# Moving the load and hi/lo split of w_in from the projection stage into the modulation stage, with narrower w_ada chunks and the bias summed in place

A Trainium2 kernel in raw Bass, reviewed for correctness before it was run.

## The reference

~~~python
import math
import jax, jax.numpy as jnp
from jax import lax
import numpy as np
D_MODEL = 1024
BATCH = 1
SEQ = 256
DEPTH = 1
DEC_BATCH = 1
DEC_SEQ = 2048
PAST_LEN = 128
N_ATTN_HEADS = 4
QK_DIM = 64
V_DIM = 2 * QK_DIM
ATTN_WIDTH = N_ATTN_HEADS * V_DIM
QK_WIDTH = N_ATTN_HEADS * 2 * QK_DIM
N_FOURIER_GROUPS = 4
FOURIER_GROUP_DIM = 128
FOURIER_WIDTH = N_FOURIER_GROUPS * FOURIER_GROUP_DIM
MIX_WIDTH = ATTN_WIDTH + FOURIER_WIDTH
IN_WIDTH = 2 * QK_WIDTH + ATTN_WIDTH + FOURIER_WIDTH
D_FF = -(-8 * D_MODEL // (3 * 256)) * 256
ROPE_THETA = 10000.0
Q_BLOCK = 128
LN_EPS = 1e-5
ALPHA = (2 * DEPTH) ** 0.25
BETA = (8 * DEPTH) ** -0.25
N_MOD = 6
kernel_name = 'hymba_fnet_diffattn_deepnorm_encoder'
def _layer_norm(x):
    xf = x.astype(jnp.float32)
    mu = xf.mean(-1, keepdims=True)
    var = jnp.square(xf - mu).mean(-1, keepdims=True)
    return ((xf - mu) * lax.rsqrt(var + LN_EPS)).astype(x.dtype)
def _rms_norm(x):
    xf = x.astype(jnp.float32)
    return (xf * lax.rsqrt(jnp.mean(xf * xf, -1, keepdims=True) + LN_EPS)).astype(x.dtype)
def _rope_tables(seq):
    inv = ROPE_THETA ** (-jnp.arange(0, QK_DIM, 2, dtype=jnp.float32) / QK_DIM)
    ang = jnp.arange(seq, dtype=jnp.float32)[:, None] * inv[None, :]
    return jnp.cos(ang), jnp.sin(ang)
def _apply_rope(x, cos, sin):
    c = cos[None, :, None, None, :]
    s = sin[None, :, None, None, :]
    x1, x2 = jnp.split(x.astype(jnp.float32), 2, axis=-1)
    return jnp.concatenate([x1 * c - x2 * s, x2 * c + x1 * s], axis=-1).astype(x.dtype)
def _diff_attention(q, k, v, lam):
    b, s = q.shape[0], q.shape[1]
    nb = s // Q_BLOCK
    scale = QK_DIM ** -0.5
    qb = q.reshape(b, nb, Q_BLOCK, N_ATTN_HEADS, 2, QK_DIM).transpose(1, 0, 2, 3, 4, 5)
    def block(qi):
        sc = jnp.einsum('bqhcd,bkhcd->bhcqk', qi, k, preferred_element_type=jnp.float32) * scale
        p = jax.nn.softmax(sc, axis=-1)
        w = p[:, :, 0] - lam * p[:, :, 1]
        return jnp.einsum('bhqk,bkhd->bqhd', w.astype(v.dtype), v)
    o = lax.map(block, qb)
    return o.transpose(1, 0, 2, 3, 4).reshape(b, s, N_ATTN_HEADS, V_DIM)
def _fourier_mix(u, w_f):
    b, s, _ = u.shape
    ug = u.reshape(b, s, N_FOURIER_GROUPS, FOURIER_GROUP_DIM).astype(jnp.float32)
    f = jnp.fft.fft2(ug, axes=(1, 3), norm='ortho').real.astype(u.dtype)
    return jnp.einsum('bsgc,gcd->bsgd', f, w_f).reshape(b, s, FOURIER_WIDTH)
def _layer(x, c, l, w_ada, b_ada, w_in, lambda_q1, lambda_k1, lambda_q2, lambda_k2, subln_g,
           w_fourier, w_out, ln1_g, ln1_b, w_gate, w_up, w_down, ln2_g, ln2_b):
    b, s, _ = x.shape
    lambda_init = 0.8 - 0.6 * math.exp(-0.3 * l)
    mod = jnp.einsum('bd,de->be', jax.nn.silu(c), w_ada[l]) + b_ada[l]
    sh1, sc1, g1, sh2, sc2, g2 = jnp.split(mod[:, None, :], N_MOD, axis=-1)
    h = _layer_norm(x) * (1 + sc1) + sh1
    proj = jnp.einsum('bsd,de->bse', h, w_in[l])
    q, k, v, u = jnp.split(proj, [QK_WIDTH, 2 * QK_WIDTH, 2 * QK_WIDTH + ATTN_WIDTH], axis=-1)
    cos, sin = _rope_tables(s)
    q = _apply_rope(q.reshape(b, s, N_ATTN_HEADS, 2, QK_DIM), cos, sin)
    k = _apply_rope(k.reshape(b, s, N_ATTN_HEADS, 2, QK_DIM), cos, sin)
    v = v.reshape(b, s, N_ATTN_HEADS, V_DIM)
    lam = (jnp.exp(jnp.sum(lambda_q1[l].astype(jnp.float32) * lambda_k1[l].astype(jnp.float32)))
           - jnp.exp(jnp.sum(lambda_q2[l].astype(jnp.float32) * lambda_k2[l].astype(jnp.float32)))
           + lambda_init)
    o = _diff_attention(q, k, v, lam)
    o = _rms_norm(o) * subln_g[l] * (1 - lambda_init)
    f = _fourier_mix(u, w_fourier[l])
    mixed = jnp.concatenate([o.reshape(b, s, ATTN_WIDTH), f], axis=-1)
    mix_out = jnp.einsum('bse,ed->bsd', mixed, w_out[l])
    x = _layer_norm(ALPHA * x + (1 + g1) * mix_out) * ln1_g[l] + ln1_b[l]
    h = _layer_norm(x) * (1 + sc2) + sh2
    a = jax.nn.silu(jnp.einsum('bsd,df->bsf', h, w_gate[l])) * jnp.einsum('bsd,df->bsf', h, w_up[l])
    ffn = jnp.einsum('bsf,fd->bsd', a, w_down[l])
    x = _layer_norm(ALPHA * x + (1 + g2) * ffn) * ln2_g[l] + ln2_b[l]
    return x
def setup_inputs(seed: int = 0) -> dict:
    key = jax.random.key(seed)
    ks = jax.random.split(key, 24)
    nrm = lambda k, shape, s: jax.random.normal(k, shape, jnp.float32) * s
    w_in = nrm(ks[4], (DEPTH, D_MODEL, IN_WIDTH), D_MODEL ** -0.5)
    v_scale = jnp.concatenate([jnp.ones((2 * QK_WIDTH,), jnp.float32),
                               jnp.full((ATTN_WIDTH,), BETA, jnp.float32),
                               jnp.ones((FOURIER_WIDTH,), jnp.float32)])
    w_in = w_in * v_scale
    return {
        'x_prompt': nrm(ks[0], (BATCH, SEQ, D_MODEL), 1.0),
        'x_sample': nrm(ks[1], (DEC_BATCH, DEC_SEQ, D_MODEL), 1.0),
        'c_prompt': nrm(ks[2], (BATCH, D_MODEL), 1.0),
        'c_sample': nrm(ks[3], (DEC_BATCH, D_MODEL), 1.0),
        'w_ada': nrm(ks[5], (DEPTH, D_MODEL, N_MOD * D_MODEL), 0.1 * D_MODEL ** -0.5),
        'b_ada': nrm(ks[6], (DEPTH, N_MOD * D_MODEL), 0.01),
        'w_in': w_in,
        'lambda_q1': nrm(ks[7], (DEPTH, QK_DIM), 0.1),
        'lambda_k1': nrm(ks[8], (DEPTH, QK_DIM), 0.1),
        'lambda_q2': nrm(ks[9], (DEPTH, QK_DIM), 0.1),
        'lambda_k2': nrm(ks[10], (DEPTH, QK_DIM), 0.1),
        'subln_g': 1.0 + nrm(ks[11], (DEPTH, V_DIM), 0.02),
        'w_fourier': nrm(ks[12], (DEPTH, N_FOURIER_GROUPS, FOURIER_GROUP_DIM, FOURIER_GROUP_DIM), FOURIER_GROUP_DIM ** -0.5),
        'w_out': nrm(ks[13], (DEPTH, MIX_WIDTH, D_MODEL), BETA * MIX_WIDTH ** -0.5),
        'ln1_g': 1.0 + nrm(ks[14], (DEPTH, D_MODEL), 0.02),
        'ln1_b': nrm(ks[15], (DEPTH, D_MODEL), 0.02),
        'w_gate': nrm(ks[16], (DEPTH, D_MODEL, D_FF), BETA * D_MODEL ** -0.5),
        'w_up': nrm(ks[17], (DEPTH, D_MODEL, D_FF), BETA * D_MODEL ** -0.5),
        'w_down': nrm(ks[18], (DEPTH, D_FF, D_MODEL), BETA * D_FF ** -0.5),
        'ln2_g': 1.0 + nrm(ks[19], (DEPTH, D_MODEL), 0.02),
        'ln2_b': nrm(ks[20], (DEPTH, D_MODEL), 0.02),
    }
def reference(x_prompt, x_sample, c_prompt, c_sample, w_ada, b_ada, w_in, lambda_q1, lambda_k1,
              lambda_q2, lambda_k2, subln_g, w_fourier, w_out, ln1_g, ln1_b, w_gate, w_up, w_down,
              ln2_g, ln2_b):
    y_prompt = x_prompt
    y_sample = x_sample
    for l in range(DEPTH):
        y_prompt = _layer(y_prompt, c_prompt, l, w_ada, b_ada, w_in, lambda_q1, lambda_k1, lambda_q2,
                          lambda_k2, subln_g, w_fourier, w_out, ln1_g, ln1_b, w_gate, w_up, w_down,
                          ln2_g, ln2_b)
        y_sample = _layer(y_sample, c_sample, l, w_ada, b_ada, w_in, lambda_q1, lambda_k1, lambda_q2,
                          lambda_k2, subln_g, w_fourier, w_out, ln1_g, ln1_b, w_gate, w_up, w_down,
                          ln2_g, ln2_b)
    return (y_prompt, y_sample)
_drawn_inputs = setup_inputs
def setup_inputs(seed=0):
    import zlib
    import numpy as np
    out = dict(_drawn_inputs(seed))
    spreads = {}
    factors = {'lambda_q1': 31.712,
     'lambda_k1': 49.64,
     'lambda_q2': 24.467,
     'lambda_k2': 38.392,
     'subln_g': 61.69,
     'ln1_g': 23.651,
     'ln1_b': 23.459,
     'ln2_g': 23.545,
     'ln2_b': 24.214,
     'w_gate': 4.852,
     'w_up': 4.733,
     'w_down': 4.731}
    for name, (base, spread) in spreads.items():
        noise = np.random.default_rng([zlib.crc32(name.encode()), seed]).standard_normal(out[name].shape)
        drawn = base * np.exp(spread * noise) if base else spread * noise
        out[name] = __import__('jax').numpy.asarray(drawn.astype(out[name].dtype))
    for name, factor in factors.items():
        out[name] = (out[name] * factor).astype(out[name].dtype)
    return out
~~~

## The kernel before

This version passed the check below.

Parts that the change does not touch are left out, as marked.

~~~python
from contextlib import ExitStack
import concourse.bass as bass
from concourse import mybir
F32 = mybir.dt.float32
F32R = mybir.dt.float32r
ALU = mybir.AluOpType
ACT = mybir.ActivationFunctionType
AX_X = mybir.AxisListType.X
P = 128
D = 1024
KD = D // P
PROMPT, SAMPLE = 256, 2048
PT, ST = PROMPT // P, SAMPLE // P
NT = PT + ST
HEADS, QK, MAPS = 4, 64, 2
GROUPS = 4
WIDTH = 2048
MOD = 6 * D
FF = 2816
FT = FF // P
EPS = 1e-5
F32_MAX = 3.4028234663852886e38
ALPHA = 2 ** 0.25
LAMBDA_INIT = 0.8 - 0.6
BLOCK_TILES = 6
SH1, SC1, G1, SH2, SC2, G2 = range(6)
class Scope:
# ... lines 28 to 31 left out
    def sb(self, name, shape, dt=F32):
        return self.ctx.enter_context(self.nc.sbuf_tensor(f"{self.tag}_{name}", shape, dt))
    def ps(self, name, shape, dt=F32):
        return self.ctx.enter_context(self.nc.psum_tensor(f"{self.tag}_{name}", shape, dt))
    def sem(self, name):
        self.sems.append(self.nc.alloc_semaphore(f"{self.tag}_{name}"))
# ... lines 38 to 81 left out
    v.tensor_scalar(bits, n, 127.0, 2.0 ** 23, ALU.add, ALU.mult)
    dve.drain()
    v.tensor_scalar(q, r, 1.9875691500e-4, None, ALU.mult)
    dve.drain()
    for c in (1.3981999507e-3, 8.3334519073e-3, 4.1665795894e-2, 1.6666665459e-1, 5.0000001201e-1, 1.0):
        v.scalar_tensor_tensor(q, q, c, r, ALU.add, ALU.mult)
        dve.drain()
    v.scalar_tensor_tensor(out, q, 1.0, bits.bitcast(F32), ALU.add, ALU.mult)
    dve.drain()
def modulation(nc, keep, cT, w_ada, b_ada, mod_rows, lam_in):
    with ExitStack() as ctx:
        s = Scope(nc, ctx, "mod")
        RING, HALF, NCH = 4, MOD // 2, MOD // 2 // 512
        wa = s.sb("wa", [P, RING, HALF])
        c_in = s.sb("c_in", [P, KD, 2])
        c_silu = s.sb("c_silu", [P, KD, 2])
        bias = s.sb("bias", [2, MOD])
        rows = s.sb("rows", [2, MOD])
        lam_v = s.sb("lam_v", [1, 4, QK])
        lam_p = s.sb("lam_p", [1, 2, QK])
        lam_s = s.sb("lam_s", [1, 8])
        exp_work = s.sb("exp_work", [1, 4, 2])
        exp_bits = s.sb("exp_bits", [1, 2], mybir.dt.int32)
        acc = s.ps("acc", [2, NCH, 512])
        cols = s.ps("cols", [P, 32, 2])
        lamb = s.ps("lamb", [P, 512])
        in_landed, c_landed, silu_done = s.sem("in_landed"), s.sem("c_landed"), s.sem("silu_done")
        w_landed = [s.sem(f"w_landed{i}") for i in range(RING)]
        w_used, rows_done = s.sem("w_used"), s.sem("rows_done")
        cols_done = s.sem("cols_done")
        lam_diff, lamb_done, stored = s.sem("lam_diff"), s.sem("lamb_done"), s.sem("stored")
        dve_step, kept = s.sem("dve_step"), s.sem("kept")
        chunks = [(h, k) for h in range(2) for k in range(KD)]
        block = ctx.enter_context(nc.Block())
        @block.sync
        def _(sp):
            sp.dma_start(c_in[:], cT).then_inc(c_landed, 16)
            for i, (h, k) in enumerate(chunks):
                if i >= RING:
                    sp.wait_ge(w_used, i - RING + 1)
                sp.dma_start(wa[:, i % RING, :],
                             w_ada[k * P:(k + 1) * P, h * HALF:(h + 1) * HALF]).then_inc(w_landed[i % RING], 16)
                if i == 0:
                    for r in range(2):
                        sp.dma_start(bias[r:r + 1, :], b_ada).then_inc(in_landed, 16)
                    sp.dma_start(lam_v[:], lam_in).then_inc(in_landed, 16)
                    sp.dma_start(keep["ident"][:], keep["ident_in"]).then_inc(in_landed, 16)
                    sp.dma_start(keep["subln"][:], keep["subln_in"]).then_inc(in_landed, 16)
            sp.wait_ge(rows_done, 2 * NCH)
            sp.dma_start(mod_rows, rows[:]).then_inc(stored, 16)
            sp.wait_ge(stored, 16)
        @block.scalar
        def _(act):
            act.wait_ge(c_landed, 16)
            nc.scalar.activation(c_silu[:], c_in[:], ACT.Silu).then_inc(silu_done, 1)
        @block.tensor
        def _(pe):
            pe.wait_ge(silu_done, 1)
            for i, (h, k) in enumerate(chunks):
                pe.wait_ge(w_landed[i % RING], 16 * (i // RING + 1))
                if k == 0 and h:
                    pe.wait_ge(rows_done, NCH * h)
                for n in range(NCH):
                    m = nc.tensor.matmul(acc[:, n, :], c_silu[:, k, :], wa[:, i % RING, n * 512:(n + 1) * 512],
                                         start=(k == 0), stop=(k == KD - 1))
                m.then_inc(w_used, 1)
            pe.wait_ge(in_landed, 16 * 5)
            pe.wait_ge(lam_diff, 1)
            pe.wait_ge(kept, 1)
            nc.tensor.matmul(lamb[:, 0:1], keep["ones"][0:1, :], lam_s[:, 5:6], start=True, stop=True).then_inc(lamb_done, 1)
            pe.wait_ge(rows_done, 2 * NCH)
            for n in range(32):
                part = (SH1, SC1, SH2, SC2)[n // KD] * D + (n % KD) * P
# ... lines 155 to 157 left out
        def _(dve):
            chain = Chain(dve)
            nc.vector.memset(keep["ones"][:], 1.0).then_inc(kept, 1)
            nc.vector.memset(keep["minus_half"][:], -0.5)
            dve.wait_ge(in_landed, 16 * 5)
            chain.step(nc.vector.tensor_tensor(lam_p[:], lam_v[:, 0:2, :], lam_v[:, 2:4, :], ALU.mult))
            chain.wait()
            nc.vector.tensor_reduce(lam_s[:, 0:2], lam_p[:], AX_X, ALU.add)
            chain.wait()
            exponential(nc, dve, lam_s[:, 2:4], lam_s[:, 0:2], exp_work, exp_bits[:])
            chain.step(nc.vector.tensor_tensor(lam_s[:, 4:5], lam_s[:, 3:4], lam_s[:, 2:3], ALU.subtract))
            chain.wait()
            nc.vector.tensor_scalar(lam_s[:, 5:6], lam_s[:, 4:5], -LAMBDA_INIT, None, ALU.add).then_inc(lam_diff, 1)
            for h in range(2):
                dve.wait_ge(w_used, KD * (h + 1))
                for n in range(NCH):
                    col = slice(h * HALF + n * 512, h * HALF + (n + 1) * 512)
                    nc.vector.tensor_tensor(rows[:, col], acc[:, n, :], bias[:, col], ALU.add).then_inc(rows_done, 1)
            dve.wait_ge(lamb_done, 1)
            chain.step(nc.vector.tensor_copy(keep["neg_lam"][:, 0:1], lamb[:, 0:1]))
            chain.wait()
            chain.step(nc.vector.tensor_scalar(keep["neg_lam"][:, 1:2], keep["neg_lam"][:, 0:1], -1.0, None, ALU.mult))
            chain.wait()
            chain.step(nc.vector.tensor_scalar(keep["neg_lam"][:, 2:3], keep["neg_lam"][:, 0:1],
                                               keep["neg_lam"][:, 1:2], 1.0, ALU.max, ALU.max))
            chain.wait()
            nc.vector.reciprocal(keep["lam_scale"][:], keep["neg_lam"][:, 2:3])
            nc.vector.tensor_scalar(keep["subln_g"][:], keep["subln"][:], 1.0 - LAMBDA_INIT, None, ALU.mult)
            dve.wait_ge(cols_done, 1)
            for n in range(4):
                add = 1.0 if n % 2 else 0.0
                nc.vector.tensor_scalar(keep["mod"][:, n * KD:(n + 1) * KD, :], cols[:, n * KD:(n + 1) * KD, :],
                                        add, None, ALU.add)
def project(nc, keep, x, w_in, rope, q_d, k_d, v_d, u_d):
    with ExitStack() as ctx:
        s = Scope(nc, ctx, "proj")
        w_hi = s.sb("w_hi", [P, KD, WIDTH], F32R)
        w_lo = s.sb("w_lo", [P, KD, WIDTH], F32R)
        w_raw = s.sb("w_raw", [P, 2, WIDTH])
        x_in = s.sb("x_in", [P, 2, D])
        x_n = s.sb("x_n", [P, 2, D])
        h_raw = s.sb("h_raw", [P, KD, P])
        h_hi = s.sb("h_hi", [P, 2, KD, P], F32R)
        h_lo = s.sb("h_lo", [P, 2, KD, P], F32R)
        rot = s.sb("rot", [P, 2, 2, QK])
        turned = s.sb("turned", [P, 2, 2, 512])
        out = s.sb("out", [P, 1, WIDTH])
        stats = s.sb("stats", [P, 2, 2, 6])
        mv = s.sb("mv", [P, 2, 4])
        tp = s.ps("tp", [P, KD, P])
        acc = s.ps("acc", [P, 4, 512])
        qk_tp = s.ps("qk_tp", [P, 2, HEADS, P])
        qk_cols = s.sb("qk_cols", [P, 2, HEADS, P])
        qk_tp_done, qk_copied, qk_stored = s.sem("qk_tp_done"), s.sem("qk_copied"), s.sem("qk_stored")
        x_landed = [s.sem("x_landed0"), s.sem("x_landed1")]
        rot_landed = [s.sem("rot_landed0"), s.sem("rot_landed1")]
        w_landed = [s.sem("w_landed0"), s.sem("w_landed1")]
        w_hi_done, w_lo_done = s.sem("w_hi_done"), s.sem("w_lo_done")
        dve_step, var_done, rstd_done = s.sem("dve_step"), s.sem("var_done"), s.sem("rstd_done")
        xn_done, tp_done, h_done = s.sem("xn_done"), s.sem("tp_done"), s.sem("h_done")
        hhi_done, hlo_done = s.sem("hhi_done"), s.sem("hlo_done")
        chunk_done = [s.sem(f"chunk{c}_done") for c in range(4)]
        turned_done, qk_out, vu_out = s.sem("turned_done"), s.sem("qk_out"), s.sem("vu_out")
        stored = s.sem("stored")
        block = ctx.enter_context(nc.Block())
        def by_head(dram, t):
            if isinstance(t, int) and t < PT:
# ... lines 225 to 227 left out
        def _(sp):
# ... lines 229 to 231 left out
                sp.dma_start(x_in[:, slot, :], x[t]).then_inc(x_landed[slot], 16)
            def load_rot(t, slot):
                if at(t, 2):
                    sp.wait_ge(turned_done, 2 * (t - 1))
                sp.dma_start(rot[:, slot, :, :], rope[t]).then_inc(rot_landed[slot], 16)
            load(0, 0)
            load(1, 1)
            load_rot(0, 0)
            load_rot(1, 1)
            for k in range(KD):
                if k >= 2:
                    sp.wait_ge(w_lo_done, k - 1)
                sp.dma_start(w_raw[:, k % 2, :], w_in[k * P:(k + 1) * P, :]).then_inc(w_landed[k % 2], 16)
            def store_qk(t, pair, i):
                sp.wait_ge(qk_copied, t)
                for n, dram in enumerate((q_d, k_d)):
                    sp.dma_start(dram.rearrange("(h g) c (i q) -> g i c h q", h=HEADS, i=2)[pair][i],
                                 qk_cols[:, n, :, :]).then_inc(qk_stored, 16)
            def body(t, slot, pair):
                if not (isinstance(t, int) and t >= NT - 2):
                    load(t + 2, slot)
                    load_rot(t + 2, slot)
                if at(t, 1):
                    store_qk(t, pair if slot else pair - 1, 1 - slot)
                sp.wait_ge(vu_out, 2 * t + 2)
                sp.dma_start(by_head(v_d, t), out[:, 0, 1024:1536].rearrange("p (h d) -> p h d", h=HEADS)).then_inc(stored, 16)
                sp.dma_start(u_d[t], out[:, 0, 1536:2048]).then_inc(stored, 16)
            body(0, 0, 0)
            body(1, 1, 0)
# ... lines 261 to 269 left out
        def _(act):
            def split_h(t, slot):
                act.wait_ge(h_done, t + 1)
                if at(t, 2):
                    act.wait_ge(chunk_done[3], t - 1)
                nc.scalar.activation(h_hi[:, slot, :, :], h_raw[:], ACT.Copy).then_inc(hhi_done, 1)
            def copy_qk(t):
                act.wait_ge(qk_tp_done, t)
                if at(t, 2):
                    act.wait_ge(qk_stored, 32 * (t - 1))
                nc.scalar.activation(qk_cols[:], qk_tp[:], ACT.Copy).then_inc(qk_copied, 1)
            split_h(0, 0)
            for k in range(KD):
                act.wait_ge(w_landed[k % 2], 16 * (k // 2 + 1))
                nc.scalar.activation(w_hi[:, k, :], w_raw[:, k % 2, :], ACT.Copy).then_inc(w_hi_done, 1)
            def body(t, slot):
                if not last(t):
                    split_h(t + 1, 1 - slot)
                if at(t, 1):
                    copy_qk(t)
                    act.wait_ge(stored, 32 * t)
                for c in (2, 3):
                    act.wait_ge(chunk_done[c], t + 1)
                    nc.scalar.activation(out[:, 0, c * 512:(c + 1) * 512], acc[:, c, :], ACT.Copy).then_inc(vu_out, 1)
            over_tiles(act, body)
            copy_qk(NT)
        @block.gpsimd
        def _(pool):
# ... lines 298 to 300 left out
            def split_l(t, slot):
                pool.wait_ge(hhi_done, t + 1)
                if at(t, 2):
                    pool.wait_ge(chunk_done[3], t - 1)
                nc.gpsimd.tensor_tensor(h_lo[:, slot, :, :], h_raw[:], h_hi[:, slot, :, :].bitcast(F32),
                                        ALU.subtract).then_inc(hlo_done, 1)
# ... lines 307 to 320 left out
        def _(pe):
            def transposes(t, slot):
# ... lines 323 to 327 left out
                m.then_inc(tp_done, 1)
            def products(c, k, slot):
                cols = slice(c * 512, (c + 1) * 512)
                nc.tensor.matmul(acc[:, c, :], h_hi[:, slot, k, :], w_hi[:, k, cols], start=(k == 0), stop=False)
# ... lines 332 to 337 left out
                    pe.wait_ge(qk_copied, t - 1)
                for n in range(2 * HEADS):
                    m = nc.tensor.transpose(qk_tp[:, n // HEADS, n % HEADS, :], out[:, 0, n * P:(n + 1) * P], keep["ident"][:])
                m.then_inc(qk_tp_done, 1)
            transposes(0, 0)
            def body(t, slot):
                if not last(t):
                    transposes(t + 1, 1 - slot)
                pe.wait_ge(hlo_done, t + 1)
                if isinstance(t, int) and t == 0:
                    for k in range(KD):
                        pe.wait_ge(w_lo_done, k + 1)
                        for c in range(4):
                            m = products(c, k, slot)
                            if k == KD - 1:
                                m.then_inc(chunk_done[c], 1)
                    return
                for c in range(4):
                    if c < 2:
                        pe.wait_ge(turned_done, 2 * t + c - 1)
                    else:
                        pe.wait_ge(vu_out, 2 * t + c - 3)
                    for k in range(KD):
                        m = products(c, k, slot)
                    m.then_inc(chunk_done[c], 1)
                    if c == 0:
                        turn_qk(t)
            over_tiles(pe, body)
            turn_qk(NT)
        @block.vector
        def _(dve):
            chain = Chain(dve)
            def norm(t, slot):
                dve.wait_ge(x_landed[slot], 16 * ((t - slot) // 2 + 1) if isinstance(t, int) else x_count(t, slot))
                if at(t, 2):
                    dve.wait_ge(tp_done, t - 1)
# ... lines 374 to 387 left out
                dve.wait_ge(tp_done, t + 1)
                if at(t, 1):
                    dve.wait_ge(hlo_done, t)
                for k in range(KD):
                    ins = nc.vector.tensor_scalar(h_raw[:, k, :], tp[:, k, :], keep["mod"][:, KD + k, g:g + 1],
                                                  keep["mod"][:, k, g:g + 1], ALU.mult, ALU.add)
                ins.then_inc(h_done, 1)
            norm(0, 0)
            modulate(0, 0)
            for k in range(KD):
                dve.wait_ge(w_hi_done, k + 1)
                nc.vector.tensor_tensor(w_lo[:, k, :], w_raw[:, k % 2, :], w_hi[:, k, :].bitcast(F32),
                                        ALU.subtract).then_inc(w_lo_done, 1)
            def body(t, slot, loads):
                if not last(t):
                    counts[1 - slot] = 16 * loads
                    norm(t + 1, 1 - slot)
                    modulate(t + 1, 1 - slot)
                if at(t, 1):
                    dve.wait_ge(qk_out, 2 * t)
                half = QK // 2
                for c in (0, 1):
                    dve.wait_ge(chunk_done[c], t + 1)
                    if c == 0:
                        dve.wait_ge(rot_landed[slot], 16 * ((t - slot) // 2 + 1) if isinstance(t, int) else rot_value[slot])
                    src = acc[:, c, :].rearrange("p (m d) -> p m d", d=QK)
                    direct = turned[:, c, 0, :].rearrange("p (m d) -> p m d", d=QK)
# ... lines 415 to 461 left out
def attention_sample(nc, keep, q_d, k_d, v_d, att_d):
    with ExitStack() as ctx:
        s = Scope(nc, ctx, "att")
        LAST = HEADS * ST
        ITEMS_W = 4
        HALF = ST // 2 * P
# ... lines 468 to 513 left out
        def _(sp):
            def load_q(m, index, slot):
                if not isinstance(m, int) or m >= 2:
                    sp.wait_ge(qsplit_done, m - 1)
                for half in range(2):
                    sp.dma_start(q_raw[half * QK:(half + 1) * QK, slot, :, :],
                                 q_d.rearrange("p (m c) q -> p c m q", m=MAPS)[index]).then_inc(q_landed[slot], 16)
            def load_kv(head):
                if not isinstance(head, int):
# ... lines 523 to 530 left out
                for half in range(2):
                    kts = slice(half * ST // 2, (half + 1) * ST // 2)
                    sp.dma_start(v_raw[:, kts, :],
                                 v_d[:LAST].rearrange("(h t) p d -> h p t d", t=ST)[head][:, kts]).then_inc(v_landed, 16)
            load_q(0, 1, 0)
            load_kv(0)
# ... lines 537 to 634 left out
        def _(act):
            def split_q(slot, landed):
# ... lines 637 to 639 left out
                m.then_inc(qhi_done, 1)
            def split_w(st, item):
                t = st.back(2)
                for i in range(item, item + 2):
# ... lines 644 to 646 left out
                    nc.scalar.activation(w_hi[:, t.c // 2, 4 * i:4 * i + 4, t.c % 2 * P:t.c % 2 * P + P],
                                         ring[:, i % 2, :, :], ACT.Copy).then_inc(whi_done, 1)
                    if i % 2:
                        if i > 1 or st.at(3):
                            act.wait_ge(odd_lo_done, 2 * (st.N - 2) + i // 2)
                        nc.scalar.activation(w_raw[:], ring[:, 1, :, :], ACT.Copy).then_inc(ring_read[1], 1)
            split_q(0, 32)
            split_q(1, 32)
            def step(st):
                live = not st.known or st.N < LAST
                if st.n == 0 and live:
# ... lines 658 to 660 left out
                    for i in range(4):
                        cols = slice(i % 2 * HALF, (i % 2 + 1) * HALF)
                        nc.scalar.activation(k_t[:, i // 2, cols], k_raw[:, i // 2, cols], ACT.Copy).then_inc(khi_done, 1)
                for mp in range(MAPS):
                    if mp == 1 and st.odd and 5 <= (st.N if st.known else 5):
                        p = st.half - 2
                        act.wait_ge(pv_done, 2 * p + 2)
                        if not st.known or p >= 2:
                            act.wait_ge(f_done, p - 1)
                        nc.scalar.activation(z[:, (st.c - 5) // 2 % 2, :], o[:, (st.c - 5) // 2 % 2, 0:2 * P], ACT.Copy).then_inc(z_done, 1)
                        if not st.known or p >= 1:
                            act.wait_ge(x_done, p)
# ... lines 673 to 685 left out
                if live and st.n in (1, 3):
# ... lines 687 to 691 left out
                    kts = slice(8 * half, 8 * half + 8)
                    nc.scalar.activation(v_hi[:, kts, :], v_raw[:, kts, :], ACT.Copy).then_inc(vhi_done, 1)
                if not st.odd and 6 <= (st.N if st.known else 6):
                    p = st.half - 3
# ... lines 696 to 700 left out
        def _(pool):
# ... lines 702 to 711 left out
            split_q(1, 1)
            def split_w(st, i):
                t = st.back(2)
                cols = slice(t.c % 2 * P, t.c % 2 * P + P)
# ... lines 716 to 719 left out
            def step(st):
# ... lines 721 to 723 left out
                if weighing(st):
# ... lines 725 to 728 left out
                    pool.drain()
                    nc.gpsimd.tensor_tensor(e[:, b, 0, HALF:], e[:, b, 0, HALF:], e[:, b, 1, HALF:], ALU.add).then_inc(w2_done, 1)
                if turning(st):
                    split_w(st, 3)
# ... lines 733 to 747 left out
        def _(dve):
# ... lines 749 to 758 left out
            def split_k(st, i):
                dve.wait_ge(khi_done, 4 * st.head + i + 1)
                cols = slice(i % 2 * HALF, (i % 2 + 1) * HALF)
                nc.vector.tensor_tensor(k_t[QK:, i // 2, cols], k_raw[QK:, i // 2, cols], k_t[QK:, i // 2, cols].bitcast(F32),
                                        ALU.subtract).then_inc(klo_done, 1)
            def split_w(st, i):
                t = st.back(2)
                cols = slice(t.c % 2 * P, t.c % 2 * P + P)
# ... lines 767 to 770 left out
            def step(st):
# ... lines 772 to 803 left out
                if weighing(st):
                    dve.drain()
                    nc.vector.scalar_tensor_tensor(e[:, t.c, 0, 0:HALF], e[:, t.c, 1, 0:HALF], ratio[:, r:r + 1],
                                                   e[:, t.c, 0, 0:HALF], ALU.mult, ALU.add).then_inc(w_done, 1)
                if turning(st):
                    split_w(st, 2)
# ... lines 810 to 837 left out
def attention_prompt(nc, keep, q_d, k_d, v_d, att_d):
    with ExitStack() as ctx:
        s = Scope(nc, ctx, "atp")
        FIRST, U = HEADS * ST, HEADS * PT
# ... lines 842 to 870 left out
        def _(sp):
            for dst, src in ((k_raw, k_d), (q_raw, q_d)):
                for mp in range(MAPS):
                    for half in range(2):
                        sp.dma_start(dst[half * QK:(half + 1) * QK, mp, :, :],
                                     src.rearrange("(h g) (m c) q -> g m c h q", h=HEADS, m=MAPS)[0][mp]).then_inc(in_landed, 16)
            sp.dma_start(v_raw[:], v_d[FIRST:FIRST + U].rearrange("u p d -> p u d")).then_inc(in_landed, 16)
            sp.wait_ge(f_done, HEADS)
            sp.dma_start(att_d[FIRST // 2:FIRST // 2 + HEADS].rearrange("h p q -> p h q"), f_out[:]).then_inc(stored, 16)
            sp.wait_ge(stored, 16)
        @block.scalar
        def _(act):
            act.wait_ge(in_landed, 16 * 9)
            nc.scalar.activation(k_t[:], k_raw[:], ACT.Copy).then_inc(hi_done, 1)
            nc.scalar.activation(q_t[:, 0], q_raw[:], ACT.Copy)
            nc.scalar.activation(q_t[:, 1], q_raw[:], ACT.Copy).then_inc(hi_done, 1)
            nc.scalar.activation(v_hi[:], v_raw[:], ACT.Copy).then_inc(hi_done, 1)
            act.wait_ge(peak_done, 1)
            for u in range(U):
# ... lines 890 to 894 left out
            for h in range(HEADS):
                act.wait_ge(w_turned, h + 1)
                nc.scalar.activation(w_hi[:, h, :, :].rearrange("p t q -> p (t q)"), bank[:, h, :], ACT.Copy).then_inc(whi_done, 1)
            for h in range(HEADS):
                act.wait_ge(pv_done, h + 1)
# ... lines 900 to 942 left out
        def _(dve):
# ... lines 944 to 954 left out
            dve.drain()
            nc.vector.tensor_scalar(bias[:], peak[:], -(QK ** -0.5), None, ALU.mult).then_inc(peak_done, 1)
            dve.wait_ge(exp_done, U)
            nc.vector.reciprocal(ratio[:, 0, :], sums[:, :, 1])
# ... lines 959 to 968 left out
            for h in range(HEADS):
                dve.wait_ge(whi_done, h + 1)
                nc.vector.tensor_tensor(w_lo[:, h, :, :].rearrange("p t q -> p (t q)"), bank[:, h, :],
                                        w_hi[:, h, :, :].rearrange("p t q -> p (t q)").bitcast(F32), ALU.subtract).then_inc(wlo_done, 1)
            dve.wait_ge(x_done, 1)
            for u in range(U):
# ... lines 975 to 988 left out
def fourier_sample(nc, keep, u_d, w_f, chan, tab_s, four_d):
    with ExitStack() as ctx:
        s = Scope(nc, ctx, "fou")
        HT = ST // 2
        H = 512
        W = GROUPS * P
# ... lines 995 to 1160 left out
def fourier_prompt(nc, keep, u_d, w_f, chan, tab_p, four_d):
    with ExitStack() as ctx:
        s = Scope(nc, ctx, "fop")
        W = GROUPS * P
# ... lines 1165 to 1219 left out
        def _(act):
# ... lines 1221 to 1223 left out
            act.wait_ge(chan_done, 1)
            nc.scalar.activation(chan_hi[:], bank[:, 0:2, :], ACT.Copy).then_inc(hi_done, 1)
            for g in range(GROUPS):
                act.wait_ge(sums_done, g + 1)
                nc.scalar.activation(sum_hi[:, g, :], bank[:, 4 + g, :], ACT.Copy).then_inc(shi_done, 1)
        @block.vector
        def _(dve):
# ... lines 1231 to 1242 left out
def stages(eng, step):
# ... lines 1244 to 1248 left out
    for t in range(NT - 2, NT + 2):
        step(t, t % 2, t // 2)
def within(t, first, stop=NT):
    return not isinstance(t, int) or first <= t < stop
def back(t, n):
    return t - n if isinstance(t, int) else t
def mix_out(nc, keep, x, att_d, four_d, w_out, mod_rows, ln_g, ln_b, x1_d, h2_d):
    with ExitStack() as ctx:
        s = Scope(nc, ctx, "mix")
# ... lines 1258 to 1294 left out
        def _(sp):
# ... lines 1296 to 1304 left out
            for k in range(KD):
                if k >= 2:
                    sp.wait_ge(w_lo_done, k - 1)
                sp.dma_start(w_raw[:, k % 2, :], w_out[k * P:(k + 1) * P, :]).then_inc(w_landed[k % 2], 16)
                if k == 1:
                    load(0, 0, 0)
                    load(1, 1, 0)
                    for g in range(2):
                        sp.dma_start(gate[:, g, :], mod_rows[g:g + 1, G1 * D:(G1 + 1) * D].to_broadcast([P, D])).then_inc(row_landed, 16)
                    sp.dma_start(norm_g[:], ln_g.to_broadcast([P, D])).then_inc(row_landed, 16)
                    sp.dma_start(norm_b[:], ln_b.to_broadcast([P, D])).then_inc(row_landed, 16)
# ... lines 1316 to 1329 left out
        def _(act):
            def split(t, slot, pair):
                act.wait_ge(m_landed[slot], 32 * (pair + 1))
                if at(t, 2):
                    act.wait_ge(acc_done, t - 1)
                nc.scalar.activation(m_hi[:, slot, :, :], m_raw[:, slot, :, :], ACT.Copy).then_inc(mhi_done, 1)
            for k in range(KD):
                act.wait_ge(w_landed[k % 2], 16 * (k // 2 + 1))
                nc.scalar.activation(w_hi[:, k, :], w_raw[:, k % 2, :], ACT.Copy).then_inc(w_hi_done, 1)
                if k == 1:
                    split(0, 0, 0)
# ... lines 1341 to 1386 left out
        def _(pe):
            def products(k, slot, c):
                cols = slice(c * 512, (c + 1) * 512)
                dst = acc[:, slot, c, :]
# ... lines 1391 to 1393 left out
            def step(t, slot, pair):
                if within(t, 0):
# ... lines 1396 to 1398 left out
                    for k in range(KD):
                        if isinstance(t, int) and t == 0:
                            pe.wait_ge(w_lo_done, k + 1)
                        for c in range(2):
                            m = products(k, slot, c)
# ... lines 1404 to 1413 left out
        def _(dve):
            for k in range(KD):
                dve.wait_ge(w_hi_done, k + 1)
                nc.vector.tensor_tensor(w_lo[:, k, :], w_raw[:, k % 2, :], w_hi[:, k, :].bitcast(F32),
                                        ALU.subtract).then_inc(w_lo_done, 1)
            dve.wait_ge(row_landed, 64)
            nc.vector.tensor_scalar(gate[:], gate[:], 1.0, None, ALU.add)
# ... lines 1421 to 1459 left out
def ffn(nc, keep, h2_d, x1_d, w_gu, w_dn, mod_rows, ln_g, ln_b, y):
    with ExitStack() as ctx:
        s = Scope(nc, ctx, "ffn")
        BLOCKS, TILES, PARTS = NT // BLOCK_TILES, BLOCK_TILES, FT // 2
        HALF = TILES * P // 2
        BANKS = 2 * TILES
# ... lines 1466 to 1514 left out
        def _(sp):
            def weights(part, i):
                src = w_dn[part] if i == 2 else w_gu.rearrange("(t i) p c -> t i p c", i=2)[part][i]
                for c in range(2):
                    cols = slice(c * D, (c + 1) * D)
                    sp.dma_start(w_raw[:, i, cols], src[:, cols]).then_inc(w_landed[i], 16)
            def hidden(T):
                if T >= 2:
                    sp.wait_ge(hlo_done, T - 1)
                sp.dma_start(h_in[:, T % 2, :, :], h2_d[T].rearrange("p (k q) -> p k q", k=KD)).then_inc(h_landed[T % 2], 16)
            def residual(T):
                if T >= 4:
                    sp.wait_ge(y_stored[T % 4], 16 * (T // 4))
                sp.dma_start(out[:, T % 4, :], x1_d[T]).then_inc(x1_landed[T % 4], 16)
            def finish(b, first, stop):
                for T in range(TILES * b + first, TILES * b + stop):
                    sp.wait_ge(y_done, T + 1)
# ... lines 1532 to 1541 left out
            for g in range(2):
                sp.dma_start(gate2[:, g, :], mod_rows[g:g + 1, G2 * D:(G2 + 1) * D].to_broadcast([P, D])).then_inc(row_landed, 16)
            sp.dma_start(norm_g[:], ln_g.to_broadcast([P, D])).then_inc(row_landed, 16)
            sp.dma_start(norm_b[:], ln_b.to_broadcast([P, D])).then_inc(row_landed, 16)
# ... lines 1546 to 1568 left out
        def _(act):
            def split_w(i, G):
                act.wait_ge(w_landed[i], 32 * (G + 1))
                if begun(G):
                    if i == 2:
                        act.wait_ge(dn_done, BANKS * G)
                    else:
                        act.wait_ge(u_done[1], 2 * (G - 1) + i + 1)
                nc.scalar.activation(w_hi[:, i, :], w_raw[:, i, :], ACT.Copy).then_inc(whi_done[i], 1)
            def split_h(b):
                for j in range(TILES):
                    T = TILES * b + j
                    act.wait_ge(h_landed[T % 2], 16 * (T // 2 + 1))
                    if b and j == 0:
                        act.wait_ge(u_done[1], 2 * PARTS * b)
                    nc.scalar.activation(h_hi[:, :, j * P:(j + 1) * P], h_in[:, T % 2, :, :], ACT.Copy).then_inc(hhi_done, 1)
            def normalise(T):
                act.wait_ge(rstd_done, T + 1)
# ... lines 1587 to 1592 left out
            def step(b, part, G):
                split_w(2, G)
                for i in range(2):
                    U = 2 * G + i
                    for c in range(2):
                        act.wait_ge(g_done[c], U + 1)
                        if i or begun(G):
                            act.wait_ge(prod_done[c], U)
                        nc.scalar.activation(sil[:, c, :], gu[:, c, 0, 0:HALF], ACT.Silu).then_inc(silu_done[c], 1)
                        if b and is_part(part, 0) and i == 0:
                            for j in range(2):
                                normalise(TILES * (b - 1) + 2 * c + j)
                        act.wait_ge(prod_done[c], U + 1)
                        if i == 0 and c == 0 and begun(G):
                            act.wait_ge(dn_done, BANKS * G)
                        nc.scalar.activation(a_hi[:, i, c * HALF:(c + 1) * HALF], a_raw[:, c, :], ACT.Copy).then_inc(ahi_done[c], 1)
                        if b and is_part(part, 0) and i == 1 and c == 0:
                            normalise(TILES * b - 2)
# ... lines 1611 to 1619 left out
        def _(pool):
            def split_w(i, G):
                pool.wait_ge(whi_done[i], G + 1)
                nc.gpsimd.tensor_tensor(w_lo[:, i, :], w_raw[:, i, :], w_hi[:, i, :].bitcast(F32), ALU.subtract).then_inc(wlo_done[i], 1)
            def rstd(T):
                slot = T % 4
# ... lines 1626 to 1635 left out
            def step(b, part, G):
# ... lines 1637 to 1665 left out
                if is_part(part, PARTS - 1) and b < BLOCKS - 1:
                    for j in range(TILES):
                        T = TILES * (b + 1) + j
# ... lines 1669 to 1679 left out
        def _(pe):
            def step(b, part, G):
                for i in range(2):
                    U = 2 * G + i
# ... lines 1684 to 1716 left out
        def _(dve):
# ... lines 1718 to 1740 left out
            def step(b, part, G):
# ... lines 1742 to 1744 left out
                for n in range(4):
# ... lines 1746 to 1748 left out
                    if i or begun(G):
                        dve.wait_ge(alo_done[c], 2 * G + i)
                    nc.vector.tensor_tensor(a_raw[:, c, :], sil[:, c, :], gu[:, c, 1, 0:HALF], ALU.mult).then_inc(prod_done[c], 1)
                    if tail is not None:
                        for what, j in (((shift, 0), (residual, 3), (shift, 1)), ((residual, 4), (shift, 2), (residual, 5)),
# ... lines 1754 to 1774 left out
def layer(nc, debug, a):
    def scratch(name, shape):
        kind = "ExternalOutput" if debug else "Internal"
        return nc.dram_tensor(name, shape, F32, kind=kind).ap()
# ... lines 1779 to 1786 left out
    h2_d = scratch("scr_h2_d", [NT, P, KD * P])
    with ExitStack() as ctx:
        s = Scope(nc, ctx, "keep")
        keep = {
            "ident": s.sb("ident", [P, P]), "ones": s.sb("ones", [P, P]), "minus_half": s.sb("minus_half", [P, 1]),
            "mod": s.sb("mod", [P, 32, 2]), "neg_lam": s.sb("neg_lam", [P, 4]), "lam_scale": s.sb("lam_scale", [P, 1]),
            "subln": s.sb("subln", [P, 1]), "subln_g": s.sb("subln_g", [P, 1]),
            "ident_in": a["ident"], "subln_in": a["subln_g"],
        }
        modulation(nc, keep, a["cT"], a["w_ada"], a["b_ada"], mod_rows, a["lam"])
        project(nc, keep, a["x"], a["w_in"], a["rope"], q_d, k_d, v_d, u_d)
        attention_sample(nc, keep, q_d, k_d, v_d, att_d)
        attention_prompt(nc, keep, q_d, k_d, v_d, att_d)
        fourier_sample(nc, keep, u_d, a["w_f"], a["chan"], a["tab_s"], four_d)
        fourier_prompt(nc, keep, u_d, a["w_f"], a["chan"], a["tab_p"], four_d)
        mix_out(nc, keep, a["x"], att_d, four_d, a["w_out"], mod_rows, a["ln1_g"], a["ln1_b"], x1_d, h2_d)
        ffn(nc, keep, h2_d, x1_d, a["w_gu"], a["w_dn"], mod_rows, a["ln2_g"], a["ln2_b"], a["y"])
def constants():
    import numpy as np
    inv = np.float32(10000.0) ** (-np.arange(0, QK, 2, dtype=np.float32) / np.float32(QK))
# ... lines 1807 to 1826 left out
DEBUG = True
def kernel(**inputs):
# ... lines 1829 to 1846 left out
    args = {k: nc.dram_tensor(f"in_{k}", v.shape, F32, kind="ExternalInput").ap() for k, v in arrays.items()}
    y = nc.dram_tensor("y", (NT, P, D), F32, kind="ExternalOutput").ap()
# ... lines 1849 to 1854 left out
~~~

## The change

The modulation stage is bound by streaming `w_ada`, while ScalarE and VectorE mostly wait. The change uses that time to load `w_in` and split it into the `w_hi` and `w_lo` float32r halves, so the projection starts with its weights resident. The two weight tensors move to an enclosing scope shared by both stages. To make room, the `w_ada` ring holds half-width chunks and `b_ada` lands directly in `rows`, where the product is added in place.

~~~diff
--- before.py
+++ after.py
@@ -87,16 +87,17 @@
         v.scalar_tensor_tensor(q, q, c, r, ALU.add, ALU.mult)
         dve.drain()
     v.scalar_tensor_tensor(out, q, 1.0, bits.bitcast(F32), ALU.add, ALU.mult)
     dve.drain()
-def modulation(nc, keep, cT, w_ada, b_ada, mod_rows, lam_in):
+def modulation(nc, keep, cT, w_ada, b_ada, mod_rows, lam_in, w_in, w_hi, w_lo):
     with ExitStack() as ctx:
         s = Scope(nc, ctx, "mod")
         RING, HALF, NCH = 4, MOD // 2, MOD // 2 // 512
-        wa = s.sb("wa", [P, RING, HALF])
+        WIDE = HALF // 2
+        wa = s.sb("wa", [P, RING, WIDE])
+        w_raw = s.sb("w_raw", [P, 2, WIDTH])
         c_in = s.sb("c_in", [P, KD, 2])
         c_silu = s.sb("c_silu", [P, KD, 2])
-        bias = s.sb("bias", [2, MOD])
         rows = s.sb("rows", [2, MOD])
         lam_v = s.sb("lam_v", [1, 4, QK])
         lam_p = s.sb("lam_p", [1, 2, QK])
         lam_s = s.sb("lam_s", [1, 8])
@@ -106,25 +107,32 @@
         cols = s.ps("cols", [P, 32, 2])
         lamb = s.ps("lamb", [P, 512])
         in_landed, c_landed, silu_done = s.sem("in_landed"), s.sem("c_landed"), s.sem("silu_done")
         w_landed = [s.sem(f"w_landed{i}") for i in range(RING)]
+        in_w_landed = [s.sem("in_w_landed0"), s.sem("in_w_landed1")]
+        w_hi_done, w_lo_done = s.sem("w_hi_done"), s.sem("w_lo_done")
         w_used, rows_done = s.sem("w_used"), s.sem("rows_done")
         cols_done = s.sem("cols_done")
         lam_diff, lamb_done, stored = s.sem("lam_diff"), s.sem("lamb_done"), s.sem("stored")
         dve_step, kept = s.sem("dve_step"), s.sem("kept")
-        chunks = [(h, k) for h in range(2) for k in range(KD)]
+        chunks = [(h, k, q) for h in range(2) for k in range(KD) for q in range(2)]
         block = ctx.enter_context(nc.Block())
         @block.sync
         def _(sp):
             sp.dma_start(c_in[:], cT).then_inc(c_landed, 16)
-            for i, (h, k) in enumerate(chunks):
+            for i, (h, k, q) in enumerate(chunks):
                 if i >= RING:
                     sp.wait_ge(w_used, i - RING + 1)
-                sp.dma_start(wa[:, i % RING, :],
-                             w_ada[k * P:(k + 1) * P, h * HALF:(h + 1) * HALF]).then_inc(w_landed[i % RING], 16)
+                first = h * HALF + q * WIDE
+                sp.dma_start(wa[:, i % RING, :], w_ada[k * P:(k + 1) * P, first:first + WIDE]).then_inc(w_landed[i % RING], 16)
+                if i % 4 == 3:
+                    n = i // 4
+                    if n >= 2:
+                        sp.wait_ge(w_lo_done, n - 1)
+                    sp.dma_start(w_raw[:, n % 2, :], w_in[n * P:(n + 1) * P, :]).then_inc(in_w_landed[n % 2], 16)
                 if i == 0:
                     for r in range(2):
-                        sp.dma_start(bias[r:r + 1, :], b_ada).then_inc(in_landed, 16)
+                        sp.dma_start(rows[r:r + 1, :], b_ada).then_inc(in_landed, 16)
                     sp.dma_start(lam_v[:], lam_in).then_inc(in_landed, 16)
                     sp.dma_start(keep["ident"][:], keep["ident_in"]).then_inc(in_landed, 16)
                     sp.dma_start(keep["subln"][:], keep["subln_in"]).then_inc(in_landed, 16)
             sp.wait_ge(rows_done, 2 * NCH)
@@ -133,17 +141,20 @@
         @block.scalar
         def _(act):
             act.wait_ge(c_landed, 16)
             nc.scalar.activation(c_silu[:], c_in[:], ACT.Silu).then_inc(silu_done, 1)
+            for n in range(KD):
+                act.wait_ge(in_w_landed[n % 2], 16 * (n // 2 + 1))
+                nc.scalar.activation(w_hi[:, n, :], w_raw[:, n % 2, :], ACT.Copy).then_inc(w_hi_done, 1)
         @block.tensor
         def _(pe):
             pe.wait_ge(silu_done, 1)
-            for i, (h, k) in enumerate(chunks):
+            for i, (h, k, q) in enumerate(chunks):
                 pe.wait_ge(w_landed[i % RING], 16 * (i // RING + 1))
                 if k == 0 and h:
                     pe.wait_ge(rows_done, NCH * h)
-                for n in range(NCH):
-                    m = nc.tensor.matmul(acc[:, n, :], c_silu[:, k, :], wa[:, i % RING, n * 512:(n + 1) * 512],
+                for n in range(NCH // 2):
+                    m = nc.tensor.matmul(acc[:, q * NCH // 2 + n, :], c_silu[:, k, :], wa[:, i % RING, n * 512:(n + 1) * 512],
                                          start=(k == 0), stop=(k == KD - 1))
                 m.then_inc(w_used, 1)
             pe.wait_ge(in_landed, 16 * 5)
             pe.wait_ge(lam_diff, 1)
@@ -167,13 +178,20 @@
             exponential(nc, dve, lam_s[:, 2:4], lam_s[:, 0:2], exp_work, exp_bits[:])
             chain.step(nc.vector.tensor_tensor(lam_s[:, 4:5], lam_s[:, 3:4], lam_s[:, 2:3], ALU.subtract))
             chain.wait()
             nc.vector.tensor_scalar(lam_s[:, 5:6], lam_s[:, 4:5], -LAMBDA_INIT, None, ALU.add).then_inc(lam_diff, 1)
+            def split_w(n):
+                dve.wait_ge(w_hi_done, n + 1)
+                nc.vector.tensor_tensor(w_lo[:, n, :], w_raw[:, n % 2, :], w_hi[:, n, :].bitcast(F32),
+                                        ALU.subtract).then_inc(w_lo_done, 1)
             for h in range(2):
-                dve.wait_ge(w_used, KD * (h + 1))
+                for n in ((0, 1, 2), (3, 4, 5, 6))[h]:
+                    split_w(n)
+                dve.wait_ge(w_used, 2 * KD * (h + 1))
                 for n in range(NCH):
                     col = slice(h * HALF + n * 512, h * HALF + (n + 1) * 512)
-                    nc.vector.tensor_tensor(rows[:, col], acc[:, n, :], bias[:, col], ALU.add).then_inc(rows_done, 1)
+                    nc.vector.tensor_tensor(rows[:, col], acc[:, n, :], rows[:, col], ALU.add).then_inc(rows_done, 1)
+            split_w(KD - 1)
             dve.wait_ge(lamb_done, 1)
             chain.step(nc.vector.tensor_copy(keep["neg_lam"][:, 0:1], lamb[:, 0:1]))
             chain.wait()
             chain.step(nc.vector.tensor_scalar(keep["neg_lam"][:, 1:2], keep["neg_lam"][:, 0:1], -1.0, None, ALU.mult))
@@ -187,14 +205,11 @@
             for n in range(4):
                 add = 1.0 if n % 2 else 0.0
                 nc.vector.tensor_scalar(keep["mod"][:, n * KD:(n + 1) * KD, :], cols[:, n * KD:(n + 1) * KD, :],
                                         add, None, ALU.add)
-def project(nc, keep, x, w_in, rope, q_d, k_d, v_d, u_d):
+def project(nc, keep, x, w_hi, w_lo, rope, q_d, k_d, v_d, u_d):
     with ExitStack() as ctx:
         s = Scope(nc, ctx, "proj")
-        w_hi = s.sb("w_hi", [P, KD, WIDTH], F32R)
-        w_lo = s.sb("w_lo", [P, KD, WIDTH], F32R)
-        w_raw = s.sb("w_raw", [P, 2, WIDTH])
         x_in = s.sb("x_in", [P, 2, D])
         x_n = s.sb("x_n", [P, 2, D])
         h_raw = s.sb("h_raw", [P, KD, P])
         h_hi = s.sb("h_hi", [P, 2, KD, P], F32R)
@@ -210,10 +225,8 @@
         qk_cols = s.sb("qk_cols", [P, 2, HEADS, P])
         qk_tp_done, qk_copied, qk_stored = s.sem("qk_tp_done"), s.sem("qk_copied"), s.sem("qk_stored")
         x_landed = [s.sem("x_landed0"), s.sem("x_landed1")]
         rot_landed = [s.sem("rot_landed0"), s.sem("rot_landed1")]
-        w_landed = [s.sem("w_landed0"), s.sem("w_landed1")]
-        w_hi_done, w_lo_done = s.sem("w_hi_done"), s.sem("w_lo_done")
         dve_step, var_done, rstd_done = s.sem("dve_step"), s.sem("var_done"), s.sem("rstd_done")
         xn_done, tp_done, h_done = s.sem("xn_done"), s.sem("tp_done"), s.sem("h_done")
         hhi_done, hlo_done = s.sem("hhi_done"), s.sem("hlo_done")
         chunk_done = [s.sem(f"chunk{c}_done") for c in range(4)]
@@ -237,12 +250,8 @@
             load(0, 0)
             load(1, 1)
             load_rot(0, 0)
             load_rot(1, 1)
-            for k in range(KD):
-                if k >= 2:
-                    sp.wait_ge(w_lo_done, k - 1)
-                sp.dma_start(w_raw[:, k % 2, :], w_in[k * P:(k + 1) * P, :]).then_inc(w_landed[k % 2], 16)
             def store_qk(t, pair, i):
                 sp.wait_ge(qk_copied, t)
                 for n, dram in enumerate((q_d, k_d)):
                     sp.dma_start(dram.rearrange("(h g) c (i q) -> g i c h q", h=HEADS, i=2)[pair][i],
@@ -278,11 +287,8 @@
                 if at(t, 2):
                     act.wait_ge(qk_stored, 32 * (t - 1))
                 nc.scalar.activation(qk_cols[:], qk_tp[:], ACT.Copy).then_inc(qk_copied, 1)
             split_h(0, 0)
-            for k in range(KD):
-                act.wait_ge(w_landed[k % 2], 16 * (k // 2 + 1))
-                nc.scalar.activation(w_hi[:, k, :], w_raw[:, k % 2, :], ACT.Copy).then_inc(w_hi_done, 1)
             def body(t, slot):
                 if not last(t):
                     split_h(t + 1, 1 - slot)
                 if at(t, 1):
@@ -343,25 +349,19 @@
             def body(t, slot):
                 if not last(t):
                     transposes(t + 1, 1 - slot)
                 pe.wait_ge(hlo_done, t + 1)
-                if isinstance(t, int) and t == 0:
-                    for k in range(KD):
-                        pe.wait_ge(w_lo_done, k + 1)
-                        for c in range(4):
-                            m = products(c, k, slot)
-                            if k == KD - 1:
-                                m.then_inc(chunk_done[c], 1)
-                    return
                 for c in range(4):
-                    if c < 2:
+                    if not at(t, 1):
+                        pass
+                    elif c < 2:
                         pe.wait_ge(turned_done, 2 * t + c - 1)
                     else:
                         pe.wait_ge(vu_out, 2 * t + c - 3)
                     for k in range(KD):
                         m = products(c, k, slot)
                     m.then_inc(chunk_done[c], 1)
-                    if c == 0:
+                    if c == 0 and at(t, 1):
                         turn_qk(t)
             over_tiles(pe, body)
             turn_qk(NT)
         @block.vector
@@ -393,12 +393,8 @@
                                                   keep["mod"][:, k, g:g + 1], ALU.mult, ALU.add)
                 ins.then_inc(h_done, 1)
             norm(0, 0)
             modulate(0, 0)
-            for k in range(KD):
-                dve.wait_ge(w_hi_done, k + 1)
-                nc.vector.tensor_tensor(w_lo[:, k, :], w_raw[:, k % 2, :], w_hi[:, k, :].bitcast(F32),
-                                        ALU.subtract).then_inc(w_lo_done, 1)
             def body(t, slot, loads):
                 if not last(t):
                     counts[1 - slot] = 16 * loads
                     norm(t + 1, 1 - slot)
@@ -1792,10 +1788,14 @@
             "mod": s.sb("mod", [P, 32, 2]), "neg_lam": s.sb("neg_lam", [P, 4]), "lam_scale": s.sb("lam_scale", [P, 1]),
             "subln": s.sb("subln", [P, 1]), "subln_g": s.sb("subln_g", [P, 1]),
             "ident_in": a["ident"], "subln_in": a["subln_g"],
         }
-        modulation(nc, keep, a["cT"], a["w_ada"], a["b_ada"], mod_rows, a["lam"])
-        project(nc, keep, a["x"], a["w_in"], a["rope"], q_d, k_d, v_d, u_d)
+        with ExitStack() as ctx_w:
+            weights = Scope(nc, ctx_w, "w_in")
+            w_hi = weights.sb("w_hi", [P, KD, WIDTH], F32R)
+            w_lo = weights.sb("w_lo", [P, KD, WIDTH], F32R)
+            modulation(nc, keep, a["cT"], a["w_ada"], a["b_ada"], mod_rows, a["lam"], a["w_in"], w_hi, w_lo)
+            project(nc, keep, a["x"], w_hi, w_lo, a["rope"], q_d, k_d, v_d, u_d)
         attention_sample(nc, keep, q_d, k_d, v_d, att_d)
         attention_prompt(nc, keep, q_d, k_d, v_d, att_d)
         fourier_sample(nc, keep, u_d, a["w_f"], a["chan"], a["tab_s"], four_d)
         fourier_prompt(nc, keep, u_d, a["w_f"], a["chan"], a["tab_p"], four_d)
~~~

## The check

The check is the build for the chip, then a run in the instruction-level simulator with its race detector on. The run must end, and the outputs must be finite and agree with the reference within bounds. The ways it can end:

A. it passes
B. a data race: two accesses to the same memory (SBUF, PSUM or DRAM) that nothing orders, a PSUM bank conflict among them
C. a semaphore race: a wait that different increments can meet, or an increment or clear that is not ordered with a wait and can change what the wait sees
D. deadlock or hang: instructions wait on each other for ever, whether the build finds the cycle, the simulator stops, or the run times out
E. NaN or inf turns up in an output or on the way
F. wrong values: finite, but they differ from the reference by more than the check allows
G. a read of memory that was never written or still holds another tile's data, or an access out of bounds
H. the build refuses the kernel: no space, an operand or instruction that the hardware rules do not allow, or a check of the builder such as low-precision accumulation
I. the chip stops the program with an error

## The review, before the run

**SBUF space.** In modulation, `w_hi` and `w_lo` take 64 KiB each. `wa` takes 4 x 1536 x 4 B = 24 KiB, `w_raw` 16 KiB and `rows` 24 KiB. That is 192 KiB, and small tensors plus `keep` add about 3 KiB. The old projection held about 201 KiB plus `keep` and built. The Trainium skill's SBUF page puts the usable space at about 208 KiB, so this fits. The new projection needs about 185 KiB.

**w_ada ring.** There are now 32 chunks, and `w_used` rises once per chunk. Chunk i waits for `i - RING + 1`, so chunk i-4 has been consumed. `16 * (i // RING + 1)` has one load in flight per slot semaphore. VectorE waits for `2 * KD * (h + 1)`, which is 16 then 32 and matches the chunk count.

**PSUM acc.** `q * NCH // 2 + n` gives banks 0-2 and 3-5. Each 512-column product fills one bank, so `start=(k == 0)` clears only its own group. TensorE waits for `rows_done` 6 before the second half, so no bank is overwritten before it is read.

**rows in place.** Both `b_ada` rows count in `in_landed`, and VectorE waits for all five loads (80) before any work on the loaded data. Input and output of the add use the same access pattern, with one input in PSUM and one in SBUF. The store and the transposes wait for `rows_done` 12.

**w_raw ring.** Load n is issued at i = 4n+3, giving n = 0..7. For n >= 2 it waits for `w_lo_done` n-1, meaning split n-2 is complete. That split itself waited for `w_hi_done`, so ScalarE's read is finished too. ScalarE's `16 * (n // 2 + 1)` matches one outstanding load per slot.

**Deadlock, by trip.**
- VectorE runs splits 0, 1, 2 before waiting for `w_used` 16. Load 2 needs `w_lo_done` 1, which split 0 supplies; load 2 then lets chunks 12-15 through.
- Load 3 needs 2 and load 4 needs 3, both supplied by the first batch. Chunks 16-19 need `w_used` up to 16, which needs nothing from the second half.
- TensorE at chunk 16 needs `rows_done` 6, which VectorE gives before splits 3-6.
- Loads 5 and 6 need splits 3 and 4. Chunks 28-31 follow load 6. Load 7 needs 6, already available. Split 7 comes after the last row sums and depends on nothing behind it.
- The lambda product and the column transposes follow the chunk loop on TensorE and close normally.

**Projection.** The first tile now runs the general chunk loop. `at(t, 1)` skips the `turned_done`, `vu_out` and `turn_qk` steps at t = 0, which is what the old early return did. Each `chunk_done[c]` still rises once per tile. For t = 1 the first wait is `turned_done` 1, as before. The removed semaphores and `w_raw` have no remaining use in the visible code. TensorE still waits for `hlo_done`, which follows `hhi_done` and `h_done`.

**Handover between stages: least trust.** Nothing in modulation waits for `w_lo_done` 7 or 8. SyncE's last wait, on the store, needs only `rows_done` 12, which precedes `split_w(KD - 1)`. By allocation order, `rot` in the projection starts 36 KiB above the weights, and `w_raw` occupies 24-40 KiB there. So `load_rot` writes into slot 1, which split 7 reads.

This is safe only if closing the block or the scope joins the engines. The old code already needed such a join: TensorE read `rows` and VectorE read `cols` after SyncE's last wait, and the scopes then reused that memory and their semaphores. For the weights themselves there is also a chain. VectorE finishes split 7 in order, passes the later `chain.wait()` calls, and only then raises `h_done` in the projection. Split 7 had waited for `w_hi_done` 8, so that chain covers ScalarE's writes too.

**Numerics and types.** The split uses the same `ACT.Copy` into F32R and the same subtraction. Product order within each accumulation group is unchanged. All two-input VectorE operations in modulation and projection start at partition 0. No read of unwritten memory was found: every slice of `w_hi` and `w_lo` is produced for n = 0..7.

Chances: A 90%, B 4%, C 1%, D 1%, E 0.5%, F 1%, G 0.5%, H 1.5%, I 0.5%.

Forecast: A.

## The result

The version passed the check.

## Why

The version passed, so build, race detector and value check all accept it. The one other run shown is the version before, which also passed. Each slip named below is worked out from the code and not run.

**Space.** Modulation now holds `w_hi` and `w_lo` (64 KiB each), `wa` (24), `w_raw` (16) and `rows` (24), about 192 KiB plus some 3 KiB of small tensors. The Trainium skill, "SBUF — State Buffer", gives about 208 KiB usable per partition. Keeping either the full-width `wa` or the separate `bias` would add 24 KiB and pass that limit, so, with the rest as it stands, the change needs both savings.

**Bias in place.** Both `b_ada` loads are among the five counted by `dve.wait_ge(in_landed, 16 * 5)`. The add reads and writes the same columns of `rows`, and it has one PSUM and one SBUF input. TensorE and the store read `rows` only after `rows_done` reaches 12.

**Chunk counts.** 32 chunks raise `w_used` to 32, and `dve.wait_ge(w_used, 2 * KD * (h + 1))` waits for 16 and then 32. Left at `KD * (h + 1)`, VectorE would read `acc` after 8 chunks, with only k = 0..3 summed and TensorE still writing.

**Where the splits stand.** SyncE issues load n right after chunk 4n+3, and from n = 2 it first waits for `w_lo_done` n-1.
- Load 2 stands before chunks 12-15 and needs split 0. If VectorE waited for `w_used` 16 before any split, chunks 12-15 would never be sent and both engines would stop.
- Load 5 stands behind chunks 20-23. Chunk 20 needs `w_used` 17, so TensorE must have passed `pe.wait_ge(rows_done, NCH * h)`. Split 5 in the first batch would therefore close a cycle.
- Load 6 stands before chunks 28-31 and needs split 4. The second batch gives it before the wait for 32.

The batches `((0, 1, 2), (3, 4, 5, 6))` lie inside these limits.

**Ring reuse.** `sp.wait_ge(w_lo_done, n - 1)` means split n-2 is done. That split waited for `w_hi_done`, so ScalarE has left the slot too. Each slot semaphore has one load outstanding.

**First tile of the projection.** With `at(t, 1)` false at t = 0, the waits and `turn_qk` are skipped there, as the old early return did. Each accumulation group still runs k from 0 to 7. Without the guard on `turn_qk`, and unless one of its waits that are left out held it, a turn would be issued at t = 0, before this tile's q and k are in `out`, and `qk_tp_done` would run one ahead of ScalarE's count. The definition of `at` is left out; its other uses agree with this reading.

**Between the stages.** SyncE's last modulation waits follow `rows_done` 12, not split 7. If tensors are placed in the order of allocation, `rot` lies 36 KiB above the weights, inside slot 1 of `w_raw` (32-40 KiB), which load 7 fills and split 7 reads. No visible semaphore orders `load_rot` after them. The clean race check fits a join of the engines where the block or scope closes, but that code is not shown, nor are the real addresses. The weights have a visible chain of their own: VectorE raises `h_done` after split 7, and TensorE's `hlo_done` wait follows from it.

The run does not settle which of these, join or placement, kept the handover clean, nor how much time the change saves.

## On a chip

The pass leaves open whether the handover from `w_raw` to the projection's buffers is also ordered on a chip, since the code that closes a block or scope is not shown. For the VectorE hang that the skill page "VectorE: DVE Perf Modes" ties to two SBUF inputs in different quadrants, the new splits give no cause, as `w_raw` and `w_hi` both start at partition 0. No chip run is shown.

## The review in hindsight

The forecast was right. What decided it was the trip-by-trip trace of SyncE, TensorE and VectorE against each other, with loads placed at i = 4n+3, together with the space sum. Both close with numbers.

One step is weaker than it reads: "The old code already needed such a join". The cases named there have semaphore chains of their own. In allocation order the old `rows` (about 72-96 KiB) lay under the old `w_lo`, which VectorE wrote only after `cols_done`. The bank of `cols` came back as `qk_tp`, which TensorE writes after work that depends on VectorE. So these cases of memory reuse do not prove the join; of what the review named, only the reuse of semaphores points to one, and the code that frees them is left out. The new overlap of `load_rot` with `w_raw` is a place with no such visible chain, so the 4% on B rested on less evidence than stated. The review did pick that place as the one to trust least and gave the right addresses, allocation order assumed.

## What to carry to other kernels

When work moves into an earlier stage, find each engine's last wait in that stage and ask which of the moved accesses come after it. Then lay the next stage's buffers over the old ones by address to see what its first loads overwrite.

When one DMA queue carries two interleaved streams, write down which load stands before which chunk, and place the consumer's work between the earliest and latest points that this order allows. When chunks are halved, recount every wait on their semaphore.
